# A change to a kernel

A Trainium2 kernel in raw Bass. Each change is traced through the code before it is run; then its result is given, and at the end why.

## The inputs

From the reference program:

~~~python
D_MODEL = 1024
BATCH = 1
SEQ = 256
DEPTH = 1
HEAD_DIM = 64
BLK = 128
NEG_INF = -1e30
SWA_WINDOW = 128
A_Q_HEADS = 4
A_KV_HEADS = 2
A_GROUP = A_Q_HEADS // A_KV_HEADS
A_COLS = (A_Q_HEADS + 2 * A_KV_HEADS) * HEAD_DIM
DILATED_PAIRS = ((128, 1), (512, 4), (2048, 16))
B_N_GROUPS = len(DILATED_PAIRS)
B_HEADS_PER_GROUP = 4
B_HEADS = B_N_GROUPS * B_HEADS_PER_GROUP
B_COLS = 3 * B_HEADS * HEAD_DIM
SEQ_ALIGN = BLK * max(d for _, d in DILATED_PAIRS)
C_HEADS = 8
C_NOPE = 64
C_ROPE = 32
C_V = 64
Q_LORA = 256
KV_LORA = 128
ROPE_THETA = 10000.0
C_COLS = Q_LORA + KV_LORA + C_ROPE
N_IN = A_COLS + B_COLS + C_COLS
D_MIX = A_Q_HEADS * HEAD_DIM + B_HEADS_PER_GROUP * HEAD_DIM + C_HEADS * C_V
N_BUCKETS = 32
MAX_DISTANCE = 2048
N_BIAS_HEADS = A_Q_HEADS + B_HEADS
N_GROUPS = 4
EXPERTS_PER_GROUP = 8
N_EXPERTS = N_GROUPS * EXPERTS_PER_GROUP
TOP_K = 2
D_EXPERT = 256
ROW_BLK = 256
DEEPNORM_ALPHA = (2 * DEPTH) ** 0.25
DEEPNORM_BETA = (8 * DEPTH) ** -0.25
def setup_inputs(seed=0):
    out = dict(first_inputs(seed))
    for name, value in second_inputs(seed + 1).items():
        if name != "x":
            out[name + "_2"] = value
    return out
def setup_inputs(seed=0):
    import zlib
    import numpy as np
    out = dict(_drawn_inputs(seed))
    spreads = {}
    factors = {'sinks': 7.357,
     'rel_bias': 2.99,
     'mla_q_norm': 4.641,
     'b_route_group': 4.45,
     'gqa_q_norm_2': 8.0,
     'gqa_k_norm_2': 8.0,
     'mem_norm_2': 8.0,
     'diff_lambda_2': 2.882,
     'diff_subln_2': 8.0,
     'b_route_expert': 2.982}
    for name, (base, spread) in spreads.items():
        noise = np.random.default_rng([zlib.crc32(name.encode()), seed]).standard_normal(out[name].shape)
        drawn = base * np.exp(spread * noise) if base else spread * noise
        out[name] = __import__('jax').numpy.asarray(drawn.astype(out[name].dtype))
    for name, factor in factors.items():
        out[name] = (out[name] * factor).astype(out[name].dtype)
    return out
~~~

## The kernel

This version passes the check below. Parts that the changes do not touch are left out, as marked.

~~~python
import math
from contextlib import ExitStack
import numpy as np
import concourse.bass as bass
from concourse import mybir
F32 = mybir.dt.float32
BF16 = mybir.dt.bfloat16
F32R = mybir.dt.float32r
I32 = mybir.dt.int32
ALU = mybir.AluOpType
ACT = mybir.ActivationFunctionType
X = mybir.AxisListType.X
P = 128
T = 256
D = 1024
KC = D // P
COLS = 256
# ... lines 18 to 21 left out
HD = 64
A_HEADS, B_HEADS, B_GROUPS, C_HEADS = 4, 4, 3, 8
# ... lines 24 to 41 left out
LAYERS = 2
D_HEADS, G_HEADS, M_HEADS = 6, 6, 4
# ... lines 44 to 56 left out
def constants():
# ... lines 58 to 67 left out
    own = inv[p % 16][:, None]
# ... lines 69 to 121 left out
def schedule():
# ... lines 123 to 132 left out
    steps = [("A", 0, h) for h in range(A_HEADS)] + [("C", 0, h) for h in range(C_HEADS)]
# ... lines 134 to 143 left out
    turns.append((jobs, None))
    turns.append(([], "experts"))
    for l in range(LAYERS):
        jobs = [("xt2", l, tt, half) for tt in range(2) for half in range(2)]
        for n in range(6):
            jobs.append(("tile2", l, n))
            if n >= 1:
                jobs.append(("swap", l, n - 1))
        turns.append((jobs, None))
        steps = ([("D", l, h) for h in range(D_HEADS)] + [("G", l, h) for h in range(G_HEADS)]
                 + [("M", l, h) for h in range(M_HEADS)])
        tiles = [[6, 7], [8, 15], [16, 12], [13], [14], [17, 9], [18], [20], [19], [10], [22], [21], [23], [11], [], []]
        before, behind = ([[] for _ in range(len(steps) + 2)] for _ in range(2))
        before[0].append(("swap", l, 5))
        for n, own in enumerate(tiles):
            for t in own:
                if 12 <= t <= 15:
                    behind[n + 1].append(("hsq", l, t))
                    before[n + 2].append(("swap", l, t))
                if t in V_TILES:
                    behind[n + 1].append(("vn", l, t))
        for n in range(3):
            behind[6 + 2 * n].append(("hso", l, n))
        for n, s in enumerate(steps):
            turns.append((before[n] + [("tile2", l, t) for t in tiles[n]] + behind[n], s))
        turns += [([], None), ([], None)]
        turns.append(([("y2", l, s, tt) for s, tt in Y_ORDER], None))
    return turns
TURNS = schedule()
JOBS = [job for jobs, _ in TURNS for job in jobs]
JOB = {job: n for n, job in enumerate(JOBS)}
# ... lines 175 to 177 left out
STEPS = [s for _, s in TURNS if isinstance(s, tuple)]
STEP = {s: n for n, s in enumerate(STEPS)}
S_JOBS = {"A": 1, "B": 3, "C": 1, "D": 2, "G": 1, "M": 1}
T_JOBS = {"A": 1, "B": 3, "C": 1, "D": 1, "G": 1, "M": 1}
def s_first(step):
    return sum(S_JOBS[s[0]] for s in STEPS[:step])
def t_first(step):
# ... lines 185 to 190 stand in the diff
    if kind == "cnat":
        return ["c_q", "c_kv"]
    if kind == "tile1":
        n = job[1]
# ... lines 195 to 199 left out
    if kind in ("mk", "mv"):
# ... lines 201 to 207 left out
for _n, _job in enumerate(JOBS):
# ... lines 209 to 212 left out
SPLITS = []
for _job in JOBS:
    _what = _job if _job[0] in OF_TILES else _job[:-1] if _job[0] in OF_ITEMS else None
    if _what and _what not in SPLITS:
        SPLITS.append(_what)
SPLIT = {what: n for n, what in enumerate(SPLITS)}
UNIT_OWNER = [n for n, what in enumerate(SPLITS) for _ in range(1 if what[0] in OF_TILES else 2)]
def units_before(split):
    return UNIT_OWNER.index(split)
def users(split):
    what = SPLITS[split]
    return [JOB[what]] if what[0] in OF_TILES else [JOB[what + (tt,)] for tt in range(2)]
def freed_by(split):
    before = [UNIT_OWNER[u - UNITS] for u, owner in enumerate(UNIT_OWNER) if owner == split and u >= UNITS]
# ... lines 227 to 230 left out
OPENING = [SPLIT[("tile1", 0)]] + [SPLIT[("tile2", l, 0)] for l in range(LAYERS)]
# ... lines 232 to 234 left out
for _n in range(len(SPLITS)):
# ... lines 236 to 244 left out
    if _n not in AT_EXPERTS:
        SPLIT_AT.setdefault(_at, []).append(_n)
ALL = slice(None)
X_PARTS = [[(ALL, slice(4 * half, 4 * half + 4), ALL) for half in range(2)]] + [
# ... lines 249 to 257 stand in the diff
    ctx = ExitStack()
    with ctx:
        def sb(name, shape, dt=F32):
            return ctx.enter_context(nc.sbuf_tensor(name, shape, dt))
# ... lines 262 to 274 left out
        x_nat = sb("x_nat", [P, 2 * D])
# ... lines 276 to 282 left out
        probsT = sb("probsT", [P, 4 * 512])
# ... lines 284 to 292 left out
        psum = ctx.enter_context(nc.psum_tensor("psum", [P, 8, 512], F32))
        def bank(n):
            return psum[:, n, :]
# ... lines 296 to 298 left out
        ident, swap, headsum, before = c_("ident"), c_("swap"), c_("headsum"), c_("before")
# ... lines 300 to 304 left out
        mix3 = mixT[:, :].rearrange("p (k t) -> p k t", k=KC)
# ... lines 306 to 310 left out
        def raw_of(n):
            what, s = SPLITS[n], slots[:, slot_of(item_split(n))]
# ... lines 313 to 315 left out
        tile3 = tiles[:, :].rearrange("p (n t) -> p n t", n=TILES2)
        qc3 = q_c[:, :].rearrange("p (h t) -> p h t", h=C_HEADS)
        kc3 = k_c[:, :].rearrange("p (h t) -> p h t", h=C_HEADS)
        vc3 = v_c[:, :].rearrange("p (t n) -> p t n", t=2)
        bias3 = bias[:, :].rearrange("p (h t) -> p h t", h=BIAS_HEADS)
        va = v_nat[:, 0:256].rearrange("p (t n) -> p t n", t=2)
        vb = v_nat[:, 256:1792].rearrange("p (t g n) -> p t g n", t=2, g=B_GROUPS)
        v2 = v_nat[:, 0:1024].rearrange("p (t n m) -> p t n m", t=2, n=4)
# ... lines 324 to 336 left out
        mem_k = v_c[:, :].rearrange("p (l n t) -> p l n t", l=LAYERS, n=2)
        mem_v = v_nat[:, 1024:2048].rearrange("p (l t n) -> p l t n", l=LAYERS, t=2)
# ... lines 339 to 412 left out
        scores, maxed, exped = sem("scores"), sem("maxed"), sem("exped")
        normed, turned, turned_out = sem("normed"), sem("turned"), sem("turned_out")
        o_ready, o_out = sem("o_ready"), sem("o_out")
# ... lines 416 to 449 left out
        def _(sp):
# ... lines 451 to 489 left out
            def load_bunch(b, first):
                for k in FIRST_BUNCH if first else HALF_SLOTS[0] + HALF_SLOTS[1] + DOWN_SLOTS:
# ... lines 492 to 506 left out
                    else:
                        half = int(k in HALF_SLOTS[1])
                        rows = slice(4 * half, 4 * half + 4)
# ... lines 510 to 514 left out
            def small_loads():
# ... lines 516 to 521 left out
                for at, name in ((35, "diff_subln_2"), (37, "gqa_q_norm_2"), (39, "gqa_k_norm_2")):
                    for j in range(2):
                        sp.dma_start(vec_rows[at:at + 2, HD * j:HD * j + HD], ins[name]).then_inc(vec_in, 16)
# ... lines 525 to 587 left out
            for tt in range(2):
                sp.wait_ge(x_done, 2 * LAYERS - 1 + tt)
# ... lines 590 to 603 left out
        def _(pe):
# ... lines 605 to 610 left out
            def turned_product(dst, job, phase):
                pe.wait_ge(lows, SPLIT[job] + 1)
                w = split_of(SPLIT[job])
                for k in range(KC):
                    if k in (0, 4) and SPLIT[job] == OPENING[phase]:
                        pe.wait_ge(x_lows, x_part(phase, len(X_PARTS[phase]) - 2 + k // 4))
# ... lines 617 to 619 left out
            def natural_product(dst, job, low, order, waits):
                pe.wait_ge(lows, SPLIT[job[:-1]] + 1)
                w = split_of(SPLIT[job[:-1]])
                own = slice(P * job[-1], P * job[-1] + P)
# ... lines 624 to 629 left out
            def output_product(dst, job, phase):
                order = [k for a, b in MIX_PARTS[phase] for k in range(a, b)]
                waits = {a: mix_part(phase, n) for n, (a, b) in enumerate(MIX_PARTS[phase])}
# ... lines 633 to 788 left out
            def s_bank(n):
                if n >= 3:
                    owner = S_OWNER[n - 3]
                    if STEPS[owner][0] in "AB":
                        pe.wait_ge(maxed, owner + 1)
                    else:
                        pe.wait_ge(exped, owner + 1)
                return bank(n % 3)
            def run_scores(step):
                kind, l, h = STEPS[step]
                n = s_first(step)
                if kind == "A":
                    for tile in (h % 2, 2):
                        from_act(("tile1", tile))
                    base = HD * (h // 2)
                    q, k = tile3[base:base + HD, h % 2, :], tile3[base:base + HD, 2, :]
                    s = s_bank(n)
                    pe.matmul(s[:, 0:P], q[:, 0:P], k[:, 0:P], start=True, stop=True)
                    pe.matmul(s[:, P:3 * P], q[:, P:T], k[:, 0:T], start=True, stop=True).then_inc(scores, 1)
                elif kind == "C":
# ... lines 809 to 811 left out
                    s = s_bank(n)
# ... lines 813 to 815 left out
                    pe.matmul(s[:, 2 * P:3 * P], ident_b[:, :], causal_b[:, :], start=False, stop=True
                              ).then_inc(scores, 1)
                elif kind == "B":
                    for g in range(B_GROUPS):
                        from_act(("tile1", 10 + 2 * g + 1))
                    base = HD * (h % 2)
                    def qk(g):
                        return (tile3[base:base + HD, 4 + 2 * g + h // 2, :],
                                tile3[base:base + HD, 10 + 2 * g + h // 2, :])
                    s = s_bank(n)
# ... lines 826 to 828 left out
                    mm.then_inc(scores, 1)
                    s = s_bank(n + 1)
# ... lines 831 to 833 left out
                    mm.then_inc(scores, 1)
                    s = s_bank(n + 2)
                    q, k = qk(2)
                    pe.matmul(s[:, 0:T], q[:, P:T], k[:, 0:T], start=True, stop=True).then_inc(scores, 1)
                elif kind == "D":
                    pe.wait_ge(roped, max(rope_nth(l, h // 2), rope_nth(l, 3 + h // 2)))
                    banks = [s_bank(n), s_bank(n + 1)]
                    for tt in range(2):
                        for m in range(2):
                            base = HD * (h % 2) + 32 * m
                            q, k = tile3[base:base + 32, h // 2, :], tile3[base:base + 32, 3 + h // 2, :]
                            mm = pe.matmul(banks[m][:, T * tt:T * tt + T], q[:, P * tt:P * tt + P], k,
# ... lines 846 to 866 stand in the diff
                pr = probs[:, 1152 * (step % 2):1152 * (step % 2) + 1152]
                for m in range(T_JOBS[kind]):
                    n = t_first(step) + m
                    if n >= 2:
                        pe.wait_ge(turned_out, n - 1)
                    dst = bank(3 + n % 2)
                    if kind in "AC":
                        at = [0, P, 2 * P]
                    elif kind == "B":
                        at = [P * m, 3 * P + T * m, 3 * P + T * m + P]
                    else:
                        at = [0, T, P, T + P]
# ... lines 879 to 890 stand in the diff
                    from_act(("avn",))
                elif kind == "C":
                    from_act(("cv", 1))
                elif kind == "D":
# ... lines 895 to 922 stand in the diff
                for half in range(2):
                    dst = bank(4 + half)
                    for c in range(4):
# ... lines 926 to 931 left out
                for tt in range(2):
                    mm = pe.transpose(bank(7)[:, P * tt:P * tt + P], weighed2[:, tt, :], ident)
                mm.then_inc(back_ready, 1)
                if more:
                    pe.wait_ge(gathered_out, 2 * i + 2)
                    for e in range(AT_ONCE):
                        pe.wait_ge(more_in, n * (32 * AT_ONCE) + 32 * (e + 1))
                        for m, w in enumerate((more_g, more_u)):
                            for k in range(KC):
                                mm = pe.matmul(bank(6)[PLACES * e:PLACES * e + PLACES, DE * m:DE * m + DE],
# ... lines 942 to 945 left out
                else:
                    for half in range(2):
# ... lines 948 to 950 left out
                        for k in range(4 * half, 4 * half + 4):
                            for e, slot in enumerate(HALF_SLOTS[half]):
                                w = slots[:, slot].rearrange("p (m k) n -> p m k n", m=2)[:, :, k % 4, :]
                                mm = pe.matmul(bank(6)[PLACES * e:PLACES * e + PLACES, :],
# ... lines 955 to 959 left out
                if isinstance(i, int):
                    for b in range(4):
                        pe.matmul(bank(b), diagonal[:, P * (b // 2):P * (b // 2) + P],
# ... lines 963 to 982 left out
                else:
                    for e in range(AT_ONCE):
                        pe.wait_ge(more_down_in, n * (16 * AT_ONCE) + 16 * (e + 1))
                        for half in range(2):
                            for k in range(2):
                                a = D * k + 512 * half
                                mm = pe.matmul(bank((7, 5)[half])[PLACES * e:PLACES * e + PLACES, :],
# ... lines 990 to 997 left out
                for tt in range(2):
                    for half in range(2):
                        mm = pe.matmul(bank(2 * tt + half), back[:, P * tt:P * tt + P],
# ... lines 1001 to 1005 left out
            def experts():
# ... lines 1007 to 1021 left out
                for b in range(4):
                    mm = pe.matmul(bank(b), zeros_b[:, 0:P], zeros_b[:, :], start=False, stop=True, skip_group_check=True)
                    if b % 2 == 1:
                        mm.then_inc(moe_done, 1)
            j = step = drained = 0
            for jobs, what in TURNS:
# ... lines 1028 to 1035 stand in the diff
                    j += 1
                if what == "experts":
                    experts()
                elif what is not None:
                    if not opens(step):
# ... lines 1041 to 1050 stand in the diff
            chain = [0]
            def link(ins_):
                chain[0] += 1
                ins_.then_inc(act_chain, 1)
# ... lines 1055 to 1059 left out
            def take(job, j):
                kind = job[0]
                src = bank(6 + j % 2)
                act.wait_ge(p_ready, j + 1)
                if kind == "vec":
                    op = act.activation(vecs[:, :], src[:, 0:41], ACT.Copy)
                elif kind in ("xt", "x1t"):
                    k = job[1]
                    op = act.activation(xT3[:, 2 * k:2 * k + 2, :], src.rearrange("p (c t) -> p c t", c=2), ACT.Copy)
                elif kind == "cnat":
                    op = act.activation(c_nat[:, job[1], :], src[:, 0:C_COLS], ACT.Copy)
                elif kind == "tile1":
                    n = job[1]
                    q = n < 2 or 4 <= n < 10
                    op = act.activation(tile3[:, n, :], src[:, 0:T], ACT.Copy, scale=(HD ** -0.5 if q else 1.0))
                elif kind == "avn":
                    op = act.activation(va, src[:, 0:256].rearrange("p (t n) -> p t n", t=2), ACT.Copy)
                elif kind == "ct":
                    for c in range(2):
                        op = act.activation(c_qT[:, c, :], src[:, T * c:T * c + T], ACT.Copy,
                                            scale=vecs[:, 32 + c:33 + c])
                elif kind == "ckt":
                    act.activation(c_kvT, src[:, 0:T], ACT.Copy, scale=vecs[:, 34:35])
                    op = act.activation(kc3[C_NOPE:C_QK, :, :],
                                        src[0:C_ROPE, T:2 * T].unsqueeze(1).to_broadcast([C_ROPE, C_HEADS, T]),
                                        ACT.Copy)
                elif kind == "cq":
                    tt, half = job[1:]
                    op = act.activation(qc_nat[:, tt, 384 * half:384 * half + 384], src[:, 0:384], ACT.Copy)
                elif kind == "ck":
                    k = job[1]
                    op = act.activation(kc3[0:C_NOPE, 2 * k:2 * k + 2, :],
                                        src[0:C_NOPE, :].rearrange("p (c t) -> p c t", c=2), ACT.Copy)
# ... lines 1093 to 1133 left out
                elif kind == "y2":
# ... lines 1135 to 1137 left out
                    op = act.activation(y_nat[:, tt, 256 * s:256 * s + 256], src[:, 0:256], ACT.Copy)
# ... lines 1139 to 1144 left out
            def exps(step):
                kind, l, h = STEPS[step]
                act.wait_ge(maxed, step + 1)
                pr = probs[:, 1152 * (step % 2):1152 * (step % 2) + 1152]
                par = step % 2
                n_, s_ = nm[:, 4 * par:4 * par + 4], sm[:, 4 * par:4 * par + 4]
                if step >= 2:
                    act.wait_ge(turned, t_first(step - 1))
                b0 = s_first(step)
                if kind == "A":
                    act.activation(sink_e[:, 2 * par:2 * par + 2], n_[:, 0:2], ACT.Exp, bias=sink[:, h:h + 1])
# ... lines 1156 to 1158 left out
                elif kind == "B":
# ... lines 1160 to 1162 left out
                elif kind == "C":
                    s = bank(b0 % 3)
# ... lines 1165 to 1168 left out
                elif kind == "D":
                    for m in range(2):
                        for tt in range(2):
                            c = 2 * m + tt
                            op = act.activation(pr[:, T * c:T * c + T], bank((b0 + m) % 3)[:, T * tt:T * tt + T],
                                                ACT.Exp, bias=n_[:, c:c + 1], scale=32 ** -0.5,
                                                accum_out=s_[:, c:c + 1])
                else:
                    s = bank(b0 % 3)
                    for tt in range(2):
# ... lines 1179 to 1190 stand in the diff
                w = 3 * P if kind in "ABC" else 4 * P
                for m in range(T_JOBS[kind]):
# ... lines 1193 to 1199 stand in the diff
            def inverse_root(dst, src, scale=1.0, bias=0.0):
                link(act.activation(dst, src, ACT.Ln, scale=scale, bias=bias))
                return act.activation(dst, dst, ACT.Exp, scale=-0.5)
            def layer_stats(n, tt):
                act.wait_ge(ln_var, 2 * n + tt + 1)
                inverse_root(ln_rs[:, tt:tt + 1], mv3[:, tt, 1:2], bias=eps5).then_inc(ln_rstd, 1)
            def start_layer(l, tt):
# ... lines 1207 to 1211 left out
                link(inverse_root(x_rs[:, tt:tt + 1], x_sq[:, tt:tt + 1], 1.0 / D, eps6))
                act.activation(diagonal[:, P * tt:P * tt + P], ident, ACT.Copy, scale=x_rs[:, tt:tt + 1]
                               ).then_inc(x_scaled, 1)
            def high(n):
# ... lines 1216 to 1219 left out
                act.activation(split_of(n)[0], raw_of(n), ACT.Copy).then_inc(highs, 1)
            def x_high(phase, part):
                if phase == 0:
                    act.wait_ge(p_act, taken(JOB[("xt", 3)]))
                else:
                    act.wait_ge(p_dve, taken(JOB[("xt2", phase - 1, part // 2, part % 2)]))
                own = X_PARTS[phase][part]
                act.activation(a_high3[own], xT3[own], ACT.Copy).then_inc(x_highs, 1)
            def mix_high(phase, part):
                if part == 0:
# ... lines 1230 to 1236 stand in the diff
                act.wait_ge(mem_sum, 1)
                link(inverse_root(mem_rs, mem_sq))
                for tt in range(2):
                    act.activation(mem_nat[:, tt, :], mem_nat[:, tt, :], ACT.Copy, scale=mem_rs[:, tt:tt + 1]
                                   ).then_inc(mem_scaled, 1)
            def bunch(i):
                for half in range(2):
                    act.wait_ge(gathered_ready, 2 * i + half + 1)
                    act.activation(gathered[:, 4 * half:4 * half + 4, :],
                                   bank(4 + half).rearrange("p (k s) -> p k s", k=4), ACT.Copy
                                   ).then_inc(gathered_out, 1)
                act.wait_ge(gu_ready, i + 1)
                act.activation(gate_e, bank(6)[:, 0:DE], ACT.Exp, scale=-1.0).then_inc(gate_exped, 1)
                act.wait_ge(hT_ready, i + 1)
                act.activation(hiddenT, bank(4)[:, 0:256].rearrange("p (k s) -> p k s", k=2), ACT.Copy
# ... lines 1252 to 1255 left out
                act.activation(y_e[:, 0:512], bank(7), ACT.Copy).then_inc(y0_out, 1)
# ... lines 1257 to 1271 left out
                for tt in range(2):
                    layer_stats(1, tt)
            j = step = drained = 0
            gates_due = []
# ... lines 1276 to 1283 stand in the diff
                    if what == ("B", 0, 2):
                        mix_high(0, 0)
                    drained = 0
                for job in jobs:
# ... lines 1288 to 1299 left out
                    if not BY_DVE[j]:
# ... lines 1301 to 1304 left out
                        if job[0] == "y2" and job[2] == 3:
                            l, tt = job[1], job[3]
                            act.wait_ge(y_sum, 2 * l + tt + 1)
                            inverse_root(y_rs[:, tt:tt + 1], y_ms[:, tt:tt + 1], 1.0 / D, eps6).then_inc(y_rstd, 1)
# ... lines 1309 to 1320 left out
                    if job[0] == "tile2" and job[2] in GATE_TILES:
                        gates_due.append(job[1:])
                    j += 1
                if what == "experts":
                    experts()
                elif what is not None:
                    if not opens(step):
                        take_turned(step - 1)
                    for due in gates_due:
                        gate_sigmoid(*due)
# ... lines 1331 to 1337 stand in the diff
                        if STEPS[step][0] == "M":
                            mix_high(STEPS[step][1] + 1, 0)
                        else:
                            mix_high(0, 1)
                        take_turned(step)
                    elif STEPS[step][0] == "M":
                        mix_high(STEPS[step][1] + 1, 1)
# ... lines 1345 to 1348 left out
        def _(dve):
# ... lines 1350 to 1354 left out
            def rope4(dst1, dst2, cos, sin, t, last=None):
# ... lines 1356 to 1375 left out
            def lambda_sums():
                dve.wait_ge(small_in, 64)
                lp = lam_p.rearrange("p (l a b d) -> p l a b d", l=2, a=2, b=2)
                for l in range(LAYERS):
# ... lines 1380 to 1467 left out
            def exchange(l):
# ... lines 1469 to 1471 left out
                dve.tensor_copy(tile3[HD:P, 16, :], tile3[0:HD, 15, :]).then_inc(k_copied, 1)
            def maxes(step):
                kind, l, h = STEPS[step]
                par = step % 2
# ... lines 1476 to 1478 left out
                if kind in "AB" and step >= 2:
                    dve.wait_ge(turned, t_first(step - 1))
# ... lines 1481 to 1483 left out
                if kind == "A":
                    dve.wait_ge(scores, b0 + 1)
# ... lines 1486 to 1490 left out
                elif kind == "B":
                    heads = A_HEADS + h
                    dve.wait_ge(scores, b0 + 1)
# ... lines 1494 to 1496 left out
                    dve.wait_ge(scores, b0 + 2)
# ... lines 1498 to 1500 left out
                    dve.wait_ge(scores, b0 + 3)
                    link(biased(pr[:, 896:1152], bank((b0 + 2) % 3)[:, 0:T], bias3[:, heads + 2 * B_HEADS, :],
# ... lines 1503 to 1505 left out
                elif kind == "C":
                    dve.wait_ge(scores, b0 + 1)
                    s = bank(b0 % 3)
# ... lines 1509 to 1511 left out
                elif kind == "D":
                    for tt in range(2):
                        dve.wait_ge(scores, b0 + tt + 1)
                        op = dve.tensor_reduce(m_[:, 2 * tt:2 * tt + 2],
                                               bank((b0 + tt) % 3).rearrange("p (m t) -> p m t", m=2), X, ALU.max)
                    link(op)
                    dve.tensor_scalar(n_[:, 0:4], m_[:, 0:4], -(32 ** -0.5), None, ALU.mult).then_inc(maxed, 1)
                else:
                    dve.wait_ge(scores, b0 + 1)
                    link(dve.tensor_reduce(m_[:, 0:2], bank(b0 % 3).rearrange("p (m t) -> p m t", m=2), X, ALU.max))
                    dve.tensor_scalar(n_[:, 0:2], m_[:, 0:2], -(HD ** -0.5), None, ALU.mult).then_inc(maxed, 1)
            def norms(step):
                kind, l, h = STEPS[step]
                par = step % 2
                s_ = sm[:, 4 * par:4 * par + 4]
                pr = probs[:, 1152 * par:1152 * par + 1152]
                dve.wait_ge(exped, step + 1)
                w = 4 if kind == "D" else 2
                if kind == "A":
                    link(dve.tensor_tensor(s_[:, 0:2], s_[:, 0:2], sink_e[:, 2 * par:2 * par + 2], ALU.add))
                link(dve.reciprocal(s_[:, 0:w], s_[:, 0:w]))
                if kind == "D":
# ... lines 1534 to 1540 left out
                                                      s_[:, 2 + tt:3 + tt], pr[:, T * tt:T * tt + T],
                                                      ALU.mult, ALU.add)
                else:
                    cut = {"A": (P, 3 * P), "C": (P, 3 * P), "B": (384, 1152)}.get(kind, (T, 2 * T))
# ... lines 1545 to 1561 stand in the diff
                    dve.tensor_copy(mix3[rows, chunk, :], src).then_inc(o_out, 1)
            def moments(tt, values):
                for half in range(2):
                    op = dve.bn_stats(stats4[:, tt, half, :], values(tt, half))
                link(op)
                dve.bn_aggr(mv3[:, tt, :], stats4[:, tt, :, :].rearrange("p c s -> p (c s)")).then_inc(ln_var, 1)
            def centred(n, tt, ready, values):
                dve.wait_ge(ready, 32)
                dve.wait_ge(ln_var, 2 * n + tt + 1)
                for half in range(2):
                    op = dve.scalar_tensor_tensor(x_half(tt, half), values(tt, half), mv3[:, tt, 0:1],
# ... lines 1573 to 1644 left out
            def bunch(i, g, r):
# ... lines 1646 to 1670 left out
                dve.tensor_copy(back, bank(7)[:, 0:256]).then_inc(back_out, 1)
# ... lines 1672 to 1675 left out
                dve.tensor_tensor(hidden, gate_e, bank(6)[:, DE:2 * DE], ALU.mult).then_inc(hidden_done, 1)
                dve.wait_ge(y_ready, 2 * i + 2)
                dve.tensor_copy(y_e[:, 512:1024], bank(5)).then_inc(y1_out, 1)
# ... lines 1679 to 1708 left out
            def x_low_part(phase, part):
                dve.wait_ge(x_highs, x_part(phase, part))
                if phase == 0:
                    dve.wait_ge(p_ready, JOB[("cnat", 1)] + 1)
                own = X_PARTS[phase][part]
                dve.tensor_tensor(x_low3[own], xT3[own], as_f32(a_high3[own]), ALU.subtract).then_inc(x_lows, 1)
            def mix_low_part(phase, part):
                dve.wait_ge(mix_highs, mix_part(phase, part))
                own = slice(*MIX_PARTS[phase][part])
                dve.tensor_tensor(mix_low3[:, own, :], mix3[:, own, :], as_f32(a_high3[:, own, :]), ALU.subtract
                                  ).then_inc(mix_lows, 1)
            def silu(l, n):
                dve.wait_ge(sigmoid, silu_nth(l, n))
                tl = tile3[:, n, :]
# ... lines 1723 to 1725 left out
            def sub_norm(l, n):
                dve.wait_ge(p_act, taken(JOB[("hso", l, n)]))
                dve.scalar_tensor_tensor(mix3[:, n, :], mix3[:, n, :], sub_g[:, l:l + 1], sq_tile(n),
# ... lines 1729 to 1731 left out
            def gate(l, c):
                dve.wait_ge(gate_silu, silu_nth(l, GATE_TILES[c]))
                dve.wait_ge(sub_done, 3 * l + c + 1)
                dve.tensor_tensor(mix3[:, c, :], mix3[:, c, :], tile3[:, GATE_TILES[c], :], ALU.mult
                                  ).then_inc(gated, 1)
            def gained(l, m, tt):
# ... lines 1738 to 1740 left out
                own = slice(COLS * m, COLS * m + COLS)
                return dve.tensor_tensor(y_nat[:, tt, own], y_nat[:, tt, own], post_row[:, l, own], ALU.mult)
# ... lines 1743 to 1751 left out
            for jobs, what in TURNS:
                if what in STEP:
                    step = STEP[what]
                    if step == 0:
                        dve.wait_ge(bias_in, 16)
# ... lines 1757 to 1764 stand in the diff
                        silu(*due)
                    subs_due, gates_due, lows_now, lows_due = [], [], lows_due, []
                    if not jobs or jobs[0][0] != "swap":
                        for n in lows_now:
                            low(n)
                        lows_now = []
                    if what == ("B", 0, 3):
                        mix_low_part(0, 0)
                    if what[0] == "D" and what[2] == 4:
                        exchange(what[1])
                    drained = 0
                for job in jobs:
# ... lines 1777 to 1779 left out
                    if what is None:
# ... lines 1781 to 1792 left out
                    if job[0] == "xt2" and job[3] == 1:
                        for part in (2 * job[2], 2 * job[2] + 1):
                            x_low_part(job[1] + 1, part)
                    if job == ("cq", 0, 0):
                        dve.wait_ge(mem_in, 16)
                        link(rms(mem_sq[:, 0:1], mem_nat[:, 0, :], D, mem_junk, 1e-6))
                        rms(mem_sq[:, 1:2], mem_nat[:, 1, :], D, mem_junk, 1e-6).then_inc(mem_sum, 1)
# ... lines 1800 to 1808 left out
                    if job[0] == "tile2" and job[2] in GATE_TILES:
                        gates_due.append(job[1:])
                    if job == ("tile2", 0, 3):
# ... lines 1812 to 1814 left out
                        for l in range(LAYERS):
# ... lines 1816 to 1819 left out
                    if job[0] == "hso":
                        subs_due.append(job[1:])
# ... lines 1822 to 1827 left out
                        low(n)
                    lows_now = []
                if what == "experts":
                    experts()
# ... lines 1832 to 1840 stand in the diff
                        mix_low_part(0, drained + 1)
                    drained += 1
_INS = ["x", "w_in", "w_out", "sinks", "rel_bias", "mla_q_norm", "mla_kv_norm", "w_uq", "w_ukv", "ln1_g", "ln1_b",
        "w_route_group", "b_route_group", "w_route_expert", "b_route_expert", "w_expert_gate", "w_expert_up",
        "w_expert_down", "ln2_g", "ln2_b", "mem_2", "pre_norm_2", "w_in_2", "diff_lambda_2", "diff_subln_2",
        "gqa_q_norm_2", "gqa_k_norm_2", "mem_norm_2", "w_mem_kv_2", "w_out_2", "post_norm_2"]
def kernel(**inputs):
# ... lines 1848 to 1858 left out
    out = nc.dram_tensor("out_0_dram", (1, T, D), F32, kind="ExternalOutput").ap()
# ... lines 1860 to 1862 left out
~~~

## The check

Each version is built for the chip and then run in the instruction-level simulator with its race detector on. The run must end, and the outputs must be finite and agree with the reference within bounds. A version can fail by a data race, a semaphore race, a deadlock, NaN or inf, wrong values, a read of memory that it has not written, or a refusal by the build. The simulator fills memory that was never written with NaN and refuses most reads of bytes that still belong to an earlier tile. The race detector takes semaphore waits and drains, with what follows from them, as order. Queue order serves between TensorE's matmuls and transposes, except in the row-tile case below; on another engine it does not order a compute instruction's write after an earlier compute instruction's read, whatever the distance. It also counts as data races, when nothing orders them, two engines on one PSUM bank and 32-partition quadrant, reads included; two matmuls from different row tiles of one tiling mode into one bank and quadrant; and two Pool instructions in which different Q7 cores both read or both write the same 16 partitions, the cores being counted from each operand's start partition. A wait on an engine's compute instruction covers its earlier compute instructions. Most reads of SBUF or PSUM bytes last written under another tensor's name are refused, padding included.

## Change 1, to the kernel above

~~~diff
--- before.py
+++ after.py
@@ -185,6 +185,19 @@
     return sum(T_JOBS[s[0]] for s in STEPS[:step])
 def opens(step):
     return STEPS[step] in (("A", 0, 0), ("D", 0, 0), ("D", 1, 0))
+def outputs_together():
+    groups = []
+    for n, (kind, l, h) in enumerate(STEPS):
+        if kind != "B" and h % 2:
+            groups[-1].append(n)
+        else:
+            groups.append([n])
+    return groups
+OUTS = outputs_together()
+OUT_OF = {n: g for g, steps in enumerate(OUTS) for n in steps}
+def due_out(step):
+    last = step - 2
+    return OUT_OF[last] if not opens(step) and not opens(step - 1) and OUTS[OUT_OF[last]][-1] == last else None
 S_OWNER = [n for n, s in enumerate(STEPS) for _ in range(S_JOBS[s[0]])]
 def item_of(job):
     kind = job[0]
@@ -249,9 +262,9 @@
     [(ALL, slice(4 * half, 4 * half + 4), slice(P * tt, P * tt + P)) for tt in range(2) for half in range(2)]] * LAYERS
 def x_part(phase, part):
     return sum(len(parts) for parts in X_PARTS[:phase]) + part + 1
-MIX_PARTS = [[(4, 8), (0, 3), (3, 4)]] + [[(0, 6), (6, 8)]] * LAYERS
+MIX_PARTS = [[(4, 8), (0, 3), (3, 4)]] + [[(0, 7), (7, 8)]] * LAYERS
 MIX_LAST = [[("C", 0, C_HEADS - 1), ("B", 0, 1), ("B", 0, B_HEADS - 1)]] + [
-    [("G", l, G_HEADS - 1), ("M", l, M_HEADS - 1)] for l in range(LAYERS)]
+    [("M", l, M_HEADS - 3), ("M", l, M_HEADS - 1)] for l in range(LAYERS)]
 def mix_part(phase, part):
     return sum(len(parts) for parts in MIX_PARTS[:phase]) + part + 1
 def build(nc, ins, out):
@@ -846,21 +859,24 @@
                                            start=True, stop=True)
                             if tt == 1:
                                 mm.then_inc(scores, 1)
-                else:
-                    base = HD * (h % 2)
+                elif h % 2 == 0:
                     if kind == "G":
                         pe.wait_ge(k_copied, l + 1)
-                        q = tile3[base:base + HD, 12 + h // 2, :]
-                        same = base == HD * (h // 3)
-                        k = tile3[base:base + HD, 15 if same else 16, :]
                     else:
                         from_act(("tile2", l, 20 + h // 2))
-                        q = tile3[base:base + HD, 20 + h // 2, :]
-                        k = mem_k[base:base + HD, l, h // 2, :]
-                    s = s_bank(n)
+                    two = []
+                    for m in range(2):
+                        rows = slice(HD * m, HD * m + HD)
+                        if kind == "G":
+                            own = 15 if m == (h + m) // 3 else 16
+                            two.append((s_bank(n + m), tile3[rows, 12 + h // 2, :], tile3[rows, own, :]))
+                        else:
+                            two.append((s_bank(n + m), tile3[rows, 20 + h // 2, :], mem_k[rows, l, h // 2, :]))
                     for tt in range(2):
-                        mm = pe.matmul(s[:, T * tt:T * tt + T], q[:, P * tt:P * tt + P], k, start=True, stop=True)
-                    mm.then_inc(scores, 1)
+                        for s, q, k in two:
+                            mm = pe.matmul(s[:, T * tt:T * tt + T], q[:, P * tt:P * tt + P], k, start=True, stop=True)
+                            if tt == 1:
+                                mm.then_inc(scores, 1)
             def run_turn(step):
                 kind, l, h = STEPS[step]
                 pe.wait_ge(normed, step + 1)
@@ -879,12 +895,11 @@
                     for c, a in enumerate(at):
                         mm = pe.transpose(dst[:, P * c:P * c + P], pr[:, a:a + P], ident)
                     mm.then_inc(turned, 1)
-            def run_out(step):
-                kind, l, h = STEPS[step]
-                par = h % 2
-                if step >= 2:
-                    pe.wait_ge(o_out, step - 1)
-                o = bank(5)[HD * par:HD * par + HD, T * (step % 2):T * (step % 2) + T]
+            def run_out(group):
+                steps = OUTS[group]
+                kind, l, h = STEPS[steps[0]]
+                if group >= 2:
+                    pe.wait_ge(o_out, group - 1)
                 if kind == "B":
                     from_act(("bv", B_GROUPS - 1, 1))
                 elif kind == "A":
@@ -895,28 +910,34 @@
                     from_act(("vn", l, 6 + h // 2))
                 elif kind == "G":
                     from_act(("vn", l, 16))
+                def values(h, m):
+                    if kind == "A":
+                        return [va[:, tt, HD * (h // 2):HD * (h // 2) + HD] for tt in range(2)]
+                    if kind == "B":
+                        return [vb[:, tt, m, HD * h:HD * h + HD] for tt in range(2)]
+                    if kind == "C":
+                        return [vc3[:, tt, HD * h:HD * h + HD] for tt in range(2)]
+                    if kind == "D":
+                        return [v2[:, tt, h // 2, HD * (h % 2):HD * (h % 2) + HD] for tt in range(2)]
+                    if kind == "G":
+                        return [v2[:, tt, 3, HD * (h // 3):HD * (h // 3) + HD] for tt in range(2)]
+                    return [mem_v[:, l, tt, HD * h:HD * h + HD] for tt in range(2)]
                 for m in range(T_JOBS[kind]):
-                    n = t_first(step) + m
-                    pe.wait_ge(turned_out, n + 1)
-                    pt = probsT[:, 512 * (n % 4):512 * (n % 4) + 512]
-                    if kind == "A":
-                        v = [va[:, tt, HD * (h // 2):HD * (h // 2) + HD] for tt in range(2)]
-                    elif kind == "B":
-                        v = [vb[:, tt, m, HD * h:HD * h + HD] for tt in range(2)]
-                    elif kind == "C":
-                        v = [vc3[:, tt, HD * h:HD * h + HD] for tt in range(2)]
-                    elif kind == "D":
-                        v = [v2[:, tt, h // 2, HD * par:HD * par + HD] for tt in range(2)]
-                    elif kind == "G":
-                        v = [v2[:, tt, 3, HD * (h // 3):HD * (h // 3) + HD] for tt in range(2)]
-                    else:
-                        v = [mem_v[:, l, tt, HD * h:HD * h + HD] for tt in range(2)]
                     last = m == T_JOBS[kind] - 1
-                    pe.matmul(o, v[0], pt[:, 0:T], start=(m == 0), stop=False)
-                    if kind in "ABC":
-                        mm = pe.matmul(o[:, P:T], v[1], pt[:, T:T + P], start=False, stop=last)
-                    else:
-                        mm = pe.matmul(o, v[1], pt[:, T:2 * T], start=False, stop=last)
+                    pe.wait_ge(turned_out, t_first(steps[-1]) + m + 1)
+                    for tt in range(2):
+                        for step in steps:
+                            h = STEPS[step][2]
+                            n = t_first(step) + m
+                            o = bank(5)[HD * (h % 2):HD * (h % 2) + HD, T * (group % 2):T * (group % 2) + T]
+                            pt = probsT[:, 512 * (n % 4):512 * (n % 4) + 512]
+                            v = values(h, m)[tt]
+                            if tt == 0:
+                                mm = pe.matmul(o, v, pt[:, 0:T], start=(m == 0), stop=False)
+                            elif kind in "ABC":
+                                mm = pe.matmul(o[:, P:T], v, pt[:, T:T + P], start=False, stop=last)
+                            else:
+                                mm = pe.matmul(o, v, pt[:, T:2 * T], start=False, stop=last)
                 mm.then_inc(o_ready, 1)
             def bunch(i, more, n):
                 pe.wait_ge(placed, i + 1)
@@ -1028,8 +1049,8 @@
                 if what in STEP:
                     step = STEP[what]
                     run_scores(step)
-                    if not opens(step) and not opens(step - 1):
-                        run_out(step - 2)
+                    if due_out(step) is not None:
+                        run_out(due_out(step))
                     drained = 0
                 for job in jobs:
                     run(job, j)
@@ -1041,10 +1062,11 @@
                         run_turn(step - 1)
                 elif jobs == []:
                     if drained == 0:
-                        run_out(step - 1)
+                        if OUT_OF[step - 1] != OUT_OF[step]:
+                            run_out(OUT_OF[step - 1])
                         run_turn(step)
                     else:
-                        run_out(step)
+                        run_out(OUT_OF[step])
                     drained += 1
         @block.scalar
         def _(act):
@@ -1179,12 +1201,11 @@
                         op = act.activation(pr[:, T * tt:T * tt + T], s[:, T * tt:T * tt + T], ACT.Exp,
                                             bias=n_[:, tt:tt + 1], scale=HD ** -0.5, accum_out=s_[:, tt:tt + 1])
                 op.then_inc(exped, 1)
-            def outs(step):
-                h = STEPS[step][2]
-                rows = slice(HD * (h % 2), HD * (h % 2) + HD)
-                act.wait_ge(o_out, step)
-                act.wait_ge(o_ready, step + 1)
-                act.activation(mix3[rows, h // 2, :], bank(5)[rows, T * (step % 2):T * (step % 2) + T], ACT.Copy
+            def outs(group):
+                h = STEPS[OUTS[group][0]][2]
+                act.wait_ge(o_out, group)
+                act.wait_ge(o_ready, group + 1)
+                act.activation(mix3[:, h // 2, :], bank(5)[:, T * (group % 2):T * (group % 2) + T], ACT.Copy
                                ).then_inc(o_out, 1)
             def take_turned(step):
                 kind = STEPS[step][0]
@@ -1193,7 +1214,7 @@
                     n = t_first(step) + m
                     if n >= 4:
                         owner = max(s for s in range(len(STEPS)) if t_first(s) <= n - 4)
-                        act.wait_ge(o_ready, owner + 1)
+                        act.wait_ge(o_ready, OUT_OF[owner] + 1)
                     act.wait_ge(turned, n + 1)
                     act.activation(probsT[:, 512 * (n % 4):512 * (n % 4) + w], bank(3 + n % 2)[:, 0:w], ACT.Copy
                                    ).then_inc(turned_out, 1)
@@ -1230,7 +1251,7 @@
                     act.wait_ge(p_ready, max(users(SPLIT[("y1", 0) if phase == 0 else ("y2", phase - 1, 0)] - 1)) + 1)
                     if phase:
                         act.wait_ge(gated, D_HEADS // 2 * phase)
-                act.wait_ge(o_out, STEP[MIX_LAST[phase][part]] + 1)
+                act.wait_ge(o_out, OUT_OF[STEP[MIX_LAST[phase][part]]] + 1)
                 own = slice(*MIX_PARTS[phase][part])
                 act.activation(a_high3[:, own, :], mix3[:, own, :], ACT.Copy).then_inc(mix_highs, 1)
             def memory():
@@ -1276,8 +1297,8 @@
             for jobs, what in TURNS:
                 if what in STEP:
                     step = STEP[what]
-                    if not opens(step) and not opens(step - 1) and STEPS[step - 2][0] == "D":
-                        outs(step - 2)
+                    if due_out(step) is not None and STEPS[step - 2][0] == "D":
+                        outs(due_out(step))
                     exps(step)
                     if what == ("C", 0, 0):
                         memory()
@@ -1331,7 +1352,7 @@
                     gates_due = []
                     if what[0] in "DG" and STEP[what] - STEP[("D", what[1], 0)] in (4, 6, 8):
                         n = (STEP[what] - STEP[("D", what[1], 0)]) // 2 - 2
-                        act.wait_ge(o_out, step - 2)
+                        act.wait_ge(o_out, OUT_OF[STEP[("D", what[1], 2 * n)]] + 1)
                         act.activation(sq_tile(n), mix3[:, n, :], ACT.Square).then_inc(o_squared, 1)
                 elif jobs == []:
                     if drained == 0:
@@ -1545,17 +1566,16 @@
                     dve.tensor_scalar(pr[:, 0:cut[0]], pr[:, 0:cut[0]], s_[:, 0:1], None, ALU.mult)
                     op = dve.tensor_scalar(pr[:, cut[0]:cut[1]], pr[:, cut[0]:cut[1]], s_[:, 1:2], None, ALU.mult)
                 op.then_inc(normed, 1)
-            def outs(step):
-                kind, l, h = STEPS[step]
-                par = h % 2
+            def outs(group):
+                kind, l, h = STEPS[OUTS[group][0]]
                 chunk = {"A": 0, "B": 2, "C": 4, "D": 0, "G": 3, "M": 6}[kind] + h // 2
-                dve.wait_ge(o_ready, step + 1)
-                rows = slice(HD * par, HD * par + HD)
-                src = bank(5)[rows, T * (step % 2):T * (step % 2) + T]
+                dve.wait_ge(o_ready, group + 1)
+                rows = slice(HD * (h % 2), HD * (h % 2) + HD) if kind == "B" else ALL
+                src = bank(5)[rows, T * (group % 2):T * (group % 2) + T]
                 if kind in "GM":
                     n = GATE_TILES[chunk]
                     if (kind, h) == ("G", 0):
-                        dve.wait_ge(o_out, step)
+                        dve.wait_ge(o_out, group)
                     dve.wait_ge(gate_silu, silu_nth(l, n))
                     dve.tensor_tensor(mix3[rows, chunk, :], src, tile3[rows, n, :], ALU.mult).then_inc(o_out, 1)
                 else:
@@ -1757,8 +1777,8 @@
                     if not opens(step):
                         norms(step - 1)
                     maxes(step)
-                    if not opens(step) and not opens(step - 1) and STEPS[step - 2][0] != "D":
-                        outs(step - 2)
+                    if due_out(step) is not None and STEPS[step - 2][0] != "D":
+                        outs(due_out(step))
                     for due in subs_due:
                         sub_norm(*due)
                     for due in gates_due:
@@ -1832,9 +1852,10 @@
                 elif what is None and jobs == []:
                     if drained == 0:
                         norms(step)
-                        outs(step - 1)
+                        if OUT_OF[step - 1] != OUT_OF[step]:
+                            outs(OUT_OF[step - 1])
                     else:
-                        outs(step)
+                        outs(OUT_OF[step])
                     if STEPS[step][0] == "M":
                         mix_low_part(STEPS[step][1] + 1, drained)
                     else:
~~~

### Trace

1. Hunks in order.
- Tables: `OUTS`, `OUT_OF` and `due_out` pair even and odd heads, except for kind B.
- `MIX_PARTS` and `MIX_LAST` move each layer's cut from chunk 6 to chunk 7.
- `run_scores`: for G and M an even head writes two score banks (banks 0 to 2), with two increments of `scores`.
- `run_out(group)`: bank 5, columns `T * (group % 2)`, a wait on `o_out`, one `o_ready` per group.
- PE turn loop and drains use `due_out` and `OUT_OF`.
- ACT: `outs(group)` over all rows, and `take_turned`, `mix_high`, the D calls and the square all count in groups.
- DVE: `outs(group)` over all rows (half for B); its calls and drains use groups.

2. Numbering. The printed part gives A as steps 0-3 and C as 4-11. `MIX_LAST` ends at B3, so B is 12-15. Layer 0 has D 16-21, G 22-27, M 28-31, and layer 1 has 32-47. Groups: A 0-1, C 2-5, with group 5 = steps 10 and 11. B is 6, 7, 8, 9, one step each. D is 10-12, G 13-15, M 16-17, and layer 1 is 18-25. `due_out(0)` and `due_out(1)` return None because `opens` is tested first. `due_out(3)` is 0, `due_out(12)` is None (10 is not last), `due_out(13)` is 5, `due_out(14)` is 6 and `due_out(15)` is 7.

3. Do paired scores lose a bank or deadlock? Step 22: `s_bank(n)` needs `exped` of D4 (step 20), and `s_bank(n + 1)` needs job n-2, which is D5, so `exped >= 22`. `exps(21)` sits in ACT turn 21 and needs only `scores` and `turned` work that PE issued by turn 21, so there is no cycle. Step 24: jobs n-3 and n-2 belong to steps 21 and 22, both exponentiated by turn 22. At step 23 PE issues no scores; DVE waits for `b0 + 1`, the second increment of step 22's call. The last pair, step 46, is alike. Counts agree with `S_JOBS`.

4. Row tiles: rows 0-63 write bank n%3 and rows 64-127 write bank (n+1)%3. These are different banks. Two jobs later, row tile 1 returns to the bank that row tile 0 used, after the `exped` wait on that owner. The Trainium skill's TensorE page states that matmuls start and end in program order, so the first `scores` increment stands for bank n. The k choice `m == (h + m) // 3` gives tile 15 for h=0,m=0 and 16 for h=0,m=1; for h=2,m=1 it gives 15; for h=4,m=0 it gives 16. This equals the old `same`. Closed.

5. The accumulation in `run_out`: head even writes partitions 0-63, head odd 64-127, both contracting over all 128 rows. `start` clears a bank only on the quadrants written, by the skill's PSUM page, so the interleaved order tt0/h0, tt0/h1, tt1/h0, tt1/h1 keeps both sums. `turned_out >= t_first(steps[-1]) + m + 1` covers both heads. `values` gives the old slices, and the even head's `vn` wait names the same tile, as `6 + h // 2` is equal for both.

6. `probsT` reuse. `take_turned(12)` handles n=12,13,14, with owners 8,9,10; the last needs `o_ready >= 6`. PE issues `run_out(5)` in turn 13 before `run_turn(12)`, so this is met. `take_turned(13)` needs owners 11,12,12: `o_ready >= 7`, from `run_out(6)` in PE turn 14. `take_turned(14)` needs up to `o_ready >= 8`, from `run_out(7)` in turn 15. Pair phases: owner s-4 lies in a group run by turn s-1. No deadlock.

7. Bank 5 itself: can PE write group g while another engine reads group g-1? Formerly neighbouring steps had opposite parity, hence different quadrants. Now a pair reads all four quadrants through `src = bank(5)[rows, ...]` with `rows` = ALL. The column halves differ, but the Trainium skill's PSUM page makes collisions a matter of bank and quadrant, not of columns. `pe.wait_ge(o_out, group - 1)` covers only reads up to group g-2. Other edges are needed.

8. Pair after pair on DVE, groups 3 and 4 (steps 6,7 and 8,9). `outs(3)` is in DVE turn 9. PE runs group 4 in turn 11. In turn 10 PE does `run_turn(9)`, waiting for `normed >= 10`, raised in DVE turn 10 after `outs(3)`. Ordered. Pair after pair on ACT, groups 10 and 11: `outs(10)` opens ACT turn 19; `run_out(11)` in turn 21 needs `turned_out` of step 19, from ACT turn 20. Ordered. Group 13 after ACT's `outs(12)` (turn 23): `turned_out` of step 23 comes in ACT turn 24. Ordered. Last pair, group 17 after 16: `outs(16)` in DVE turn 31, then `norms(31)` in the drain, for which `run_turn(31)` waits. Ordered.

9. Pair followed by a single, groups 5 and 6, leaves one turn instead of two. DVE turn 13 does `norms(12)`, `maxes(13)`, then `outs(5)`, which reads bank 5, partitions 0-127, columns 256-511. PE turn 13 does `run_scores(13)`, `run_out(5)`, jobs, `run_turn(12)` (waits `normed >= 13`, raised before `outs(5)`). PE turn 14 does `run_scores(14)`, whose three banks are owned by step 13 and wait for `maxed >= 14`, raised by `maxes(13)`, also before `outs(5)`. Then `run_out(6)` waits `o_out >= 5`, met by groups 0-4. It waits `from_act(("bv", 2, 1))` and `turned_out` up to 15.

10. Does `turned_out` carry an edge through ACT? `take_turned(12)` in ACT turn 13 waits `o_ready >= 6` and `turned`, both PE work. `exps(13)` waits `maxed >= 14`, before `outs(5)`. `mix_high(0, 0)` waits `o_out >= 6` but belongs to ("B", 0, 2), turn 14, after `take_turned(12)`. No edge from `outs(5)` appears. The jobs of turn 13 and their bank or `lows` waits are left out; one might wait on a DVE event after `outs(5)`, but no printed line shows it.

11. So group 6 writes bank 5, partitions 0-63, while DVE may still read partitions 0-63 of that bank for group 5. Single after single is clean: group 7 writes 64-127 while `outs(6)` reads 0-63, and `o_out >= 6` covers group 5. Groups 9 to 10 and 17 to 18 have the output products between them, which need mix lows made after the drains.

12. Remaining counts. `mix_high(phase, 0)` for layer 0 waits `o_out >= 17`, chunks 0-6 finished with group 16; part 1 waits 18. For C7 it is 6, for B1 8, for B3 10. The squares at D offsets 4, 6, 8 wait for groups 10, 11, 12, whose ACT copies are at offsets 3, 5, 7. DVE's `outs(13)` waits `o_out >= 13`, keeping the mixed increments in order. GM gate operands now span all rows of one tile, on equal partitions.

13. Weighing: values, counts and deadlock questions close. The move from paired C to single B leaves bank 5 shared by PE's write for B0 and DVE's read for C6/C7 without a visible order, and the detector counts that as a data race. The doubt rests on the unseen job waits in turn 13. The forecast is a PSUM bank conflict.

Verdict before the run: it fails with a data race (chance of passing: 30 in 100).

### Result

The version failed with a data race.

~~~text
PsumBankConflict: PSUM bank conflict (core 0): PE WRITE(psum) and the earlier DVE READ(psum) both use PSUM bank 5, partitions 0-31, and nothing orders them: the earlier instruction is DVE instruction #185 and engine PE is only synchronized with DVE instructions through #184.
Prior Instruction I-6203 : DVE TensorCopy wait:S[o_ready]>=6 out=[dt.float32@mixT_set+1792:[[2048, 128], [1, 256]]] in=[dt.float32@psum_set+2816:[[4096, 128], [1, 256]]]  update:S[o_out]++1
Current Instruction I-1412 :  PE Matmult wait:S[turned_out]>=13 out=[dt.float32@psum_set+2560:[[4096, 64], [1, 256]]] in=[dt.float32@probsT_set:[[2048, 128], [1, 256]], dt.float32@v_nat_set+256:[[2048, 128], [1, 64]]] start_tensor_calc=True stop_tensor_calc=False tile_size=(128, 64) tile_position=(0, 0) 
~~~

## Trying a fix

Steps 9 to 11 found this fault: I-6203 is `outs(5)` (`o_ready` >= 6), I-1412 the first matmul of `run_out(6)` (`turned_out` >= 13), both in bank 5. `group - 1` asks only `o_out` >= 5; neighbours that share quadrants and that no other edge orders must ask for `group`, and the patch asks it of all that share quadrants.

~~~diff
--- before.py
+++ after.py
@@ -899,6 +899,7 @@
                 steps = OUTS[group]
                 kind, l, h = STEPS[steps[0]]
-                if group >= 2:
-                    pe.wait_ge(o_out, group - 1)
+                if group >= 1:
+                    shared = len(OUTS[group]) + len(OUTS[group - 1]) > 2
+                    pe.wait_ge(o_out, group if shared else group - 1)
                 if kind == "B":
                     from_act(("bv", B_GROUPS - 1, 1))
~~~

Group 6 now waits for `o_out` >= 6, which `outs(5)` raises in DVE turn 13 after `run_out(5)`; PE asks in turn 14, so no cycle arises. Pairs wait for copies already issued in earlier turns, and 9 to 10 is covered too. Single B groups keep their separate quadrants. The next increment follows each wait through `o_ready`. The remaining risk is a second fault in left-out lines, such as a gate or a job wait. Chance of passing: 85 in 100.

The patched version passed the check.

The pass confirms the repair: B0 waits for the C6/C7 copy. It was not run on a chip. The patch cures the fault and gives up that copy's overlap with B0's products. It also spells out 9 to 10 and 17 to 18, which no run tested alone. "The next increment follows each wait through `o_ready`" is false for groups 7 to 9: there it follows the counted increments on DVE, which is also safe.

## Why change 1 failed

The rule is that collisions go by bank and quadrant whatever the column, as the check and the Trainium skill's PSUM page have it. Before the change C7 was read from partitions 64-127 only, and B0's `pe.wait_ge(o_out, step - 1)` covered C6; Reading both heads in one copy with `rows` as `ALL`, behind a wait `group - 1` that reaches only group 4, took away both protections. That page makes an actual overlap harmful on a chip: error 1004 and wrong reads. No run here shows how often such an overlap occurs.

The trace in hindsight. The trace's forecast was right, and steps 9 to 11 decided it. Step 6 is false in a side remark: in the pair phases the owner is not always step s-4. Each B step has three turned jobs, so for steps 16, 17 and 18 the owners are 14, 15 and 15. Their groups 8 and 9 run in the drains before turn 16, so no deadlock follows. In step 4, "Two jobs later" holds only when counted from row tile 1's own job n+1; job n+3 comes three jobs after row tile 0's job n.

Steps 10, 11 and 13 rested partly on left-out jobs. The message settles that for turn 13: nothing there orders PE after the copy. The exemption in step 11 of groups 9 to 10 and 17 to 18 rested on output products partly left out. The failing run stopped at an earlier pair, and the patched version waits at both places itself, so neither run settles it.

To carry over. When outputs that used disjoint PSUM quadrants are merged into one read across all quadrants, recheck the reuse wait against the immediately preceding group, above all where a paired group is followed by a single one; separate columns of one bank give no protection.
